# A change to a kernel

A Trainium2 kernel in raw Bass. Each change is traced through the code before it is run; then its result is given, and at the end why.

## The inputs

From the reference program:

~~~python
D_MODEL = 1024
BATCH = 1
SEQ = 512
DEPTH = 2
EPS = 1e-6
N_EVEN = (DEPTH + 1) // 2
N_ODD = DEPTH // 2
A_WIDTH = D_MODEL // 2
A_GROUPS = 8
CONV_A_WIDTH = 31
B_WIDTH = D_MODEL // 2
B_HEADS = 4
B_HEAD_DIM = B_WIDTH // B_HEADS
CHUNK = 128
EVEN_IN = 2 * A_WIDTH + 2 * B_WIDTH
EVEN_MIX = A_WIDTH + B_WIDTH
C_WIDTH = D_MODEL
CONV_C_WIDTH = 3
ODD_IN = 3 * C_WIDTH
PEER_HEADS = 8
N_KEYS = 128
N_EXPERTS = N_KEYS * N_KEYS
D_KEY = 256
D_KEY_HALF = D_KEY // 2
PEER_TOPK = 16
PEER_CHUNK = 128
kernel_name = "hybrid_conv_gmlp_shortconv_peer_adaln"
_drawn_inputs = setup_inputs
def setup_inputs(seed: int = 0) -> dict:
    key = jax.random.key(seed)
    ks = jax.random.split(key, 32)
    f32 = jnp.float32
    nrm = lambda k, shape, s: jax.random.normal(k, shape, f32) * s
    D = D_MODEL
    return {
        "x": nrm(ks[0], (BATCH, SEQ, D), 1.0),
        "c": nrm(ks[1], (BATCH, D), 1.0),
        "mod_w": nrm(ks[2], (DEPTH, D, 6 * D), 0.5 * D ** -0.5),
        "mod_b": nrm(ks[3], (DEPTH, 6 * D), 0.02),
        "norm1_g": 1.0 + nrm(ks[4], (DEPTH, D), 0.02),
        "norm2_g": 1.0 + nrm(ks[5], (DEPTH, D), 0.02),
        "ev_w_in": nrm(ks[6], (N_EVEN, D, EVEN_IN), D ** -0.5),
        "ev_conv_w": nrm(ks[7], (N_EVEN, CONV_A_WIDTH, A_WIDTH), CONV_A_WIDTH ** -0.5),
        "ev_conv_b": nrm(ks[8], (N_EVEN, A_WIDTH), 0.02),
        "ev_cln_g": 1.0 + nrm(ks[9], (N_EVEN, A_WIDTH), 0.02),
        "ev_cln_b": nrm(ks[10], (N_EVEN, A_WIDTH), 0.02),
        "ev_gln_g": 1.0 + nrm(ks[11], (N_EVEN, B_WIDTH), 0.02),
        "ev_gln_b": nrm(ks[12], (N_EVEN, B_WIDTH), 0.02),
        "ev_ws": nrm(ks[13], (N_EVEN, B_HEADS, CHUNK, CHUNK), CHUNK ** -0.5),
        "ev_bs": nrm(ks[14], (N_EVEN, B_HEADS, CHUNK), 0.02),
        "ev_w_out": nrm(ks[15], (N_EVEN, EVEN_MIX, D), EVEN_MIX ** -0.5),
        "od_w_in": nrm(ks[16], (N_ODD, D, ODD_IN), D ** -0.5),
        "od_conv_w": nrm(ks[17], (N_ODD, CONV_C_WIDTH, C_WIDTH), CONV_C_WIDTH ** -0.5),
        "od_w_out": nrm(ks[18], (N_ODD, C_WIDTH, D), C_WIDTH ** -0.5),
        "pk_wq": nrm(ks[19], (DEPTH, D, PEER_HEADS * D_KEY), D ** -0.5),
        "pk_subkeys": nrm(ks[20], (DEPTH, 2, N_KEYS, D_KEY_HALF), D_KEY_HALF ** -0.5),
        "pk_u": nrm(ks[21], (DEPTH, N_EXPERTS, D), D ** -0.5),
        "pk_v": nrm(ks[22], (DEPTH, N_EXPERTS, D), 1.0),
        "final_g": 1.0 + nrm(ks[23], (D,), 0.02),
    }
def setup_inputs(seed=0):
    import zlib
    import numpy as np
    out = dict(_drawn_inputs(seed))
    spreads = {}
    factors = {'ev_cln_g': 3.003,
     'ev_cln_b': 3.17,
     'ev_gln_g': 3.475,
     'ev_gln_b': 3.734,
     'ev_bs': 3.338,
     'final_g': 2.901}
    for name, (base, spread) in spreads.items():
        noise = np.random.default_rng([zlib.crc32(name.encode()), seed]).standard_normal(out[name].shape)
        drawn = base * np.exp(spread * noise) if base else spread * noise
        out[name] = __import__('jax').numpy.asarray(drawn.astype(out[name].dtype))
    for name, factor in factors.items():
        out[name] = (out[name] * factor).astype(out[name].dtype)
    return out
~~~

## The kernel

This version passes the check below. Parts that the changes do not touch are left out, as marked.

~~~python
from contextlib import ExitStack
import numpy as np
import concourse.bass as bass
from concourse import mybir
F32 = mybir.dt.float32
F32R = mybir.dt.float32r
BF16 = mybir.dt.bfloat16
U32 = mybir.dt.uint32
I32 = mybir.dt.int32
ALU = mybir.AluOpType
ACT = mybir.ActivationFunctionType
AX_X = mybir.AxisListType.X
P = 128
D = 1024
KC = D // P
T = 512
EPS = 1e-6
AC = 512 // P
TAPS = 31
HEADS = 8
TOPK = 16
# ... lines 22 to 28 stand in the diff
EVAC = {}
_g = _b = 0
for _name, _n, _banked in [("ev_in", EV_IN, 1), ("ev_out", EV_OUT, 1), ("q0", Q_TILES, 1), ("u0", EXPERT_TILES, 1),
                           ("v0", EXPERT_TILES, 0), ("od_in", OD_IN, 1), ("od_out", OD_OUT, 1), ("q1", Q_TILES, 1),
                           ("u1", EXPERT_TILES, 1), ("v1", EXPERT_TILES, 0)]:
    BASE[_name], EVAC[_name] = _g, _b
    _g += _n
# ... lines 36 to 42 stand in the diff
TAIL_TILES = EXPERT_TILES - TB * TILES_PER_BLOCK - T // GROUP
ROWS = [(a, TOPK // (a + 1)) for a in range(TOPK // 2)]
OFFS = np.cumsum([0] + [n for _, n in ROWS]).tolist()
# ... lines 46 to 58 stand in the diff
        def sem(name):
            return ctx.enter_context(nc.semaphore(name))
        ps = [ctx.enter_context(nc.psum_tensor(f"bank{i}", [P, 512], F32)) for i in range(8)]
        x = sb("x", [P, KC, T])
        h_hi = sb("h_hi", [P, KC, T], F32R)
        h_lo = sb("h_lo", [P, KC, T], F32R)
        w_raw = sb("w_raw", [P, RING, D])
# ... lines 66 to 69 left out
        oh_j = sb("oh_j", [P, 2, GROUP, 3, NK], BF16)
# ... lines 71 to 88 left out
        i_f = sb("i_f", [P, HEADS * TOPK])
        j_f = sb("j_f", [P, HEADS * TOPK])
        gate = sb("gate", [P, HEADS, TOPK])
# ... lines 92 to 98 stand in the diff
        bs = sb("bs", [P, AC, P])
        ones = sb("ones", [P, P])
        ident = sb("ident", [P, P])
# ... lines 102 to 104 left out
        def part(at, *dims):
            n = int(np.prod(dims))
            v = shared[:, at:at + n]
            if len(dims) == 2:
                return v.rearrange("p (a b) -> p a b", a=dims[0])
            if len(dims) == 3:
                return v.rearrange("p (a b c) -> p a b c", a=dims[0], b=dims[1])
            return v
        sq = part(0, KC, T)
        PAD = TAPS - 1
        z = part(0, 4, T)
        a_pad = part(2048, AC, T + PAD + 2)
        conv = part(4224, AC, T)
        v_c = part(6272, AC, T)
        u_c = part(8320, AC, T)
        v_tok = part(10368, AC, T)
        ln_sq = part(12416, AC, T)
# ... lines 122 to 127 stand in the diff
        pick = part(4096, TOPK, NCAND)
        scores = part(8192, TB, 2 * HEADS, NK)
# ... lines 130 to 142 stand in the diff
                 "oh_ready g_mm g_ev p_ready ph_ready pl_ready z_free").split()
        S = {n: sem(n) for n in names}
        def col(name, i):
            return cols[:, COLS[name] + i:COLS[name] + i + 1]
        def modc(l, which, k):
            i = l * 6 * KC + which * KC + k
            return mod[:, i:i + 1]
# ... lines 150 to 177 stand in the diff
                    for s in range(RING):
                        load(i, s)
                def load_products(j4, s):
                    sp.dma_start(act_ring[:, s, :], act_dram[j4 * RING + s]).then_inc(act_ld[s], 16)
                    sp.dma_start(g_ring[:, s, :].rearrange("p (b t) -> p b t", t=HALF),
                                 gate_dram[:, :, j4 * RING + s, :].rearrange("b p t -> p b t")
# ... lines 184 to 200 stand in the diff
                sp.dma_start(out[:, k, :], sq[:, k, :]).then_inc(S["stored"], 16)
            sp.wait_ge(S["stored"], 16 * KC)
        @block.gpsimd
        def _(pool):
            nc.gpsimd.memset(ones[:], 1.0)
            nc.gpsimd.iota(iota_i[:], [[1, P]], base=0, channel_multiplier=0)
            nc.gpsimd.memset(ident[:], 0.0).then_inc(S["pool_chain"], 1)
# ... lines 208 to 214 stand in the diff
                for s in range(RING):
                    pool.wait_ge(S["hi_ready"], i * RING + s + 1)
                    nc.gpsimd.tensor_tensor(w_lo[:, s % 2, :], w_raw[:, s, :], w_hi[:, s % 2, :].bitcast(F32),
                                            ALU.subtract).then_inc(S["lo_ready"], 1)
        @block.scalar
        def _(act):
            chain = [0]
            def link(ins):
                chain[0] += 1
                ins.then_inc(S["act_chain"], 1)
# ... lines 225 to 231 stand in the diff
            def evacuate(grp, s, dst, func, bank, **kw):
                act.wait_ge(S["tile_done"], grp * RING + s + 1)
                nc.scalar.activation(dst, ps[bank][:], func, **kw).then_inc(S["evac"], 1)
# ... lines 235 to 244 stand in the diff
                    return
                for k in range(KC):
                    act.wait_ge(S["t_ready"], n * KC + k + 1)
                    nc.scalar.activation(h_hi[:, k, :], sq[:, k, :], ACT.Identity, bias=shift(k)
                                         ).then_inc(S["hh_ready"], 1)
            def ln_act(m, src, finish):
                act.wait_ge(S["ln_t"], 2 * m + 1)
                for c in range(AC):
                    ins = nc.scalar.activation(ln_sq[:, c, :], src[:, c, :], ACT.Square)
                ins.then_inc(S["ln_sqd"], 1)
                act.wait_ge(S["ln_var"], m + 1)
                nc.scalar.activation(stat[:, 1, :], stat[:, 0, :], ACT.Sqrt).then_inc(S["ln_sd"], 1)
# ... lines 257 to 267 stand in the diff
                    step(base + i, q[:, i, :], ACT.Copy)
                for grp in range(TB * 4):
# ... lines 270 to 274 left out
                def expert_step(grp, s):
                    rounds = grp + l * EXPERT_TILES // RING
                    if not (isinstance(grp, int) and grp == 0 and l == 0):
                        act.wait_ge(act_st[s], rounds * 16)
                    evacuate(grp + first, s, act_ring[:, s, :], ACT.Gelu, s % 2)
                    make_hi(grp + first, s + 2)
                    act.wait_ge(S["evac"], EVAC[f"u{l}"] + grp * RING + s + 1)
                    act.dma_start(act_dram[grp * RING + s], act_ring[:, s, :]).then_inc(act_st[s], 16)
# ... lines 283 to 295 left out
                at = TB * per
                with act.Fori(0, TB) as b:
                    for half in range(2):
                        act.wait_ge(g_st[half], b * 16 + (l * TB + 1) * 16)
                        with act.Fori(0, HALF // GROUP // RING) as r:
                            for s in range(RING):
                                expert_step(b * 4 + half * 2 + r + at, s)
                                for w in range(2):
                                    act.wait_ge(S["g_mm"], b * 32 + r * 8 + (l * 2 * T // GROUP + half * 16 + 2 * s + w + 1))
                                    nc.scalar.copy(
                                        gate_st[:, half, :, bass.ds(r * (RING * GROUP) + (s * GROUP + 4 * w), 4)]
                                        .rearrange("p j t -> p t j"),
                                        ps[2 + w][:].rearrange("p (t j) -> p t j", t=4)).then_inc(S["g_ev"], 1)
                        act.wait_ge(S["g_ev"], b * 32 + (l * 2 * T // GROUP + half * 16 + 16 + 2))
                        act.dma_start(gate_dram[b * 2 + half], gate_st[:, half, :, :]).then_inc(g_st[half], 16)
# ... lines 311 to 315 left out
                def prod_hi(grp, s, head=False):
                    grp, s = grp + s // RING, s % RING
                    act.wait_ge(S["p_ready"], grp * RING + (l * EXPERT_TILES + s + 1))
                    if not head:
                        act.wait_ge(S["tile_done"], (grp + first) * RING + s - 1)
                    nc.scalar.activation(h_hi[:, s % 2, :], prod[:, s % 2, :], ACT.Copy).then_inc(S["ph_ready"], 1)
                prod_hi(0, 0, True)
                last = EXPERT_TILES // RING - 1
# ... lines 324 to 327 left out
                for s in range(RING):
                    if s < RING - 1:
# ... lines 330 to 344 stand in the diff
                step(2 * c, z[:, 2 * (c % 2), :], ACT.Copy)
                step(2 * c + 1, z[:, 2 * (c % 2) + 1, :], ACT.Sigmoid)
# ... lines 347 to 350 left out
            def finish_v():
# ... lines 352 to 354 left out
                for c in range(AC):
                    act.wait_ge(S["v_tr"], c + 1)
                    nc.scalar.copy(v_tok[:, c, :], ps[2 + c % 2][:]).then_inc(S["v_tok_ready"], 1)
            def finish_a():
# ... lines 359 to 361 left out
                for c in range(AC):
                    nc.scalar.activation(h_hi[:, c, :], conv[:, c, :], ACT.Copy).then_inc(S["hh_ready"], 1)
                for c in range(AC):
                    act.wait_ge(S["bout"], c + 1)
# ... lines 366 to 371 stand in the diff
            norm_act(2, lambda k: modc(1, 0, k))
            for c in range(KC):
# ... lines 374 to 379 left out
            for c in range(KC):
                act.wait_ge(S["z_free"], c + 1)
                nc.scalar.activation(h_hi[:, c, :], y_c[:, c, :], ACT.Copy).then_inc(S["hh_ready"], 1)
# ... lines 383 to 387 left out
        def _(dve):
            chain = [0]
            def link(ins, plus=0):
                chain[0] += 1
                ins.then_inc(S["dve_chain"], 1)
                dve.wait_ge(S["dve_chain"], plus + chain[0])
# ... lines 394 to 400 left out
            def norm_dve(n, gain_col, shift):
                dve.wait_ge(S["ssum"], n + 1)
# ... lines 403 to 425 stand in the diff
                dve.wait_ge(S["ln_sd"], m + 1)
                inverse_root()
                for c in range(AC):
                    ins = V.scalar_tensor_tensor(out=src[:, c, :], in0=src[:, c, :], scalar=col(gain_name, c),
                                                 in1=stat[:, 2, :], op0=ALU.mult, op1=ALU.mult)
                ins.then_inc(S["ln_t"], 1)
# ... lines 432 to 438 stand in the diff
                with dve.Fori(0, TB) as b:
                    plus = b * LINKS
# ... lines 441 to 508 left out
                    V.tensor_tensor(gate[:], gate[:], gate_z[:].unsqueeze(2).to_broadcast([P, HEADS, TOPK]),
                                    ALU.mult).then_inc(S["tr_read"], 1)
# ... lines 511 to 537 left out
                def gated(grp, s, head=False):
                    grp, s = grp + s // RING, s % RING
                    dve.wait_ge(act_ld[s], grp * 16 + (l * EXPERT_TILES // RING + 1) * 16)
                    dve.wait_ge(g_ld[s], grp * 16 + (l * EXPERT_TILES // RING + 1) * 16)
                    if not head:
                        dve.wait_ge(S["pl_ready"], grp * RING + (l * EXPERT_TILES + s - 1))
                    V.tensor_tensor(prod[:, s % 2, :], act_ring[:, s, :], g_ring[:, s, :], ALU.mult
                                    ).then_inc(S["p_ready"], 1)
                def prod_lo(grp, s):
                    dve.wait_ge(S["ph_ready"], grp * RING + (l * EXPERT_TILES + s + 1))
                    V.tensor_tensor(h_lo[:, s % 2, :], prod[:, s % 2, :], h_hi[:, s % 2, :].bitcast(F32),
                                    ALU.subtract).then_inc(S["pl_ready"], 1)
# ... lines 550 to 559 stand in the diff
                        gated(last, s + 2)
                dve.wait_ge(S["tile_done"], first + EXPERT_TILES)
                for k in range(KC):
# ... lines 563 to 605 stand in the diff
                                ps[6 + c % 2][:].rearrange("p (n t) -> p n t", t=P),
                                bs[:, c:c + 1, :].to_broadcast([P, T // P, P]), ALU.add).then_inc(S["mixed_read"], 1)
                dve.wait_ge(S["mixed_read"], c + 1)
                V.tensor_tensor(u_c[:, c, :], u_c[:, c, :], z[:, c % 2, :], ALU.mult).then_inc(S["bout"], 1)
            for c in range(KC):
                dve.wait_ge(S["hh_ready"], KC + c + 1)
                src = conv[:, c, :] if c < AC else u_c[:, c - AC, :]
                V.tensor_tensor(h_lo[:, c, :], src, h_hi[:, c, :].bitcast(F32), ALU.subtract
                                ).then_inc(S["hl_ready"], 1)
# ... lines 615 to 620 stand in the diff
            for c in range(KC):
                m = c % 2
                dve.wait_ge(S["evac"], EVAC["od_in"] + 3 * c + 3)
# ... lines 624 to 629 left out
                V.tensor_tensor(y_c[:, c, :], y_c[:, c, :], zc[:, 2, :], ALU.mult).then_inc(S["z_free"], 1)
            dve.wait_ge(S["z_free"], KC)
            for c in range(KC):
                dve.wait_ge(S["hh_ready"], 3 * KC + KC + c + 1)
                V.tensor_tensor(h_lo[:, c, :], y_c[:, c, :], h_hi[:, c, :].bitcast(F32), ALU.subtract
                                ).then_inc(S["hl_ready"], 1)
# ... lines 636 to 640 left out
        def _(pe):
            MM = nc.tensor.matmul
# ... lines 643 to 649 stand in the diff
                o = ps[s % 2][:]
# ... lines 651 to 687 stand in the diff
                    if grp >= 2:
                        pe.wait_ge(S["sc_ev"], l * TB * 4 + grp - 1)
# ... lines 690 to 694 left out
                first, banked = BASE[f"u{l}"] // RING, EVAC[f"u{l}"]
# ... lines 696 to 705 left out
                at = TB * per
# ... lines 707 to 718 left out
                at += T // GROUP // RING
                with pe.Fori(0, EXPERT_TILES // RING - at) as i:
                    for s in range(RING):
                        project(i + (at + first), s, i * RING + (banked + at * RING + s))
                first = BASE[f"v{l}"] // RING
                pe.wait_ge(S["evac"], banked + EXPERT_TILES)
                pe.wait_ge(S["g_ev"], (l + 1) * 2 * T // GROUP + 2)
                def accumulate(grp, s, start, stop):
                    operands_ready(grp + first, s)
                    pe.wait_ge(S["ph_ready"], grp * RING + (l * EXPERT_TILES + s + 1))
                    pe.wait_ge(S["pl_ready"], grp * RING + (l * EXPERT_TILES + s + 1))
                    for k in range(KC):
                        hi = w_hi[:, s % 2, k * P:(k + 1) * P]
                        lo = w_lo[:, s % 2, k * P:(k + 1) * P]
                        MM(ps[k][:], hi, h_hi[:, s % 2, :], start=start, stop=False)
                        MM(ps[k][:], hi, h_lo[:, s % 2, :], start=False, stop=False)
                        ins = MM(ps[k][:], lo, h_hi[:, s % 2, :], start=False, stop=stop)
                    ins.then_inc(S["tile_done"], 1)
                last = EXPERT_TILES // RING - 1
                for s in range(RING):
                    accumulate(0, s, s == 0, False)
                with pe.Fori(1, last) as i:
                    for s in range(RING):
# ... lines 742 to 761 stand in the diff
                    pe.wait_ge(S["v_tok_ready"], c - 1)
                for n in range(T // P):
# ... lines 764 to 770 stand in the diff
                    pe.wait_ge(S["mixed_read"], c - 1)
                for n in range(T // P):
# ... lines 773 to 792 stand in the diff
    import concourse.bacc as bacc
    from concourse.bass_utils import run_bass_kernel_spmd
    a = {n: np.asarray(v) for n, v in inputs.items()}
    def tiles(w, order=None):
        t = w.reshape(KC, P, -1, P).transpose(2, 1, 0, 3)
        return t if order is None else t[order]
# ... lines 799 to 810 left out
    stream = np.empty((TILES, P, D), a["x"].dtype)
    at = 0
    for p in parts:
# ... lines 814 to 820 stand in the diff
        columns(a["c"]), columns(a["mod_b"]), columns(a["norm1_g"]), columns(a["norm2_g"]),
        a["ev_conv_w"][0].reshape(TAPS, AC, P).transpose(2, 1, 0).reshape(P, AC * TAPS),
        columns(a["ev_conv_b"]), columns(a["ev_cln_g"]), columns(a["ev_cln_b"]), columns(a["ev_gln_g"]),
        columns(a["ev_gln_b"]), a["od_conv_w"][0].reshape(3, KC, P).transpose(2, 1, 0).reshape(P, 3 * KC),
# ... lines 825 to 831 stand in the diff
        "ws_in": a["ev_ws"][0].transpose(2, 0, 1),
        "bs_in": np.broadcast_to(a["ev_bs"][0][None], (P, AC, P)),
# ... lines 834 to 839 left out
    act_dram = nc.dram_tensor("act_dram", [EXPERT_TILES, P, T], F32).ap()
    gate_dram = nc.dram_tensor("gate_dram", [T // HALF, P, NK, HALF], F32).ap()
    build(nc, out=out, act_dram=act_dram, gate_dram=gate_dram, **args)
# ... lines 843 to 845 left out
~~~

## The check

Each version is built for the chip and then run in the instruction-level simulator with its race detector on. The run must end, and the outputs must be finite and agree with the reference within bounds. A version can fail by a data race, a semaphore race, a deadlock, NaN or inf, wrong values, a read of memory that it has not written, or a refusal by the build. The simulator fills memory that was never written with NaN and refuses most reads of bytes that still belong to an earlier tile.

## Change 1, to the kernel above

~~~diff
--- before.py
+++ after.py
@@ -22,7 +22,12 @@
 NK = 128
 TB = T // P
 LOWEST = -3.0e38
-MOD_TILES = 2 * 6 * KC
+MOD = 2 * 6 * KC
+MOD_A = 2 * KC
+MOD_B = 4 * KC
+MOD_C = 6 * KC
+MOD_B_RING = 3
+MOD_C_ROUNDS = MOD_C // 2
 EV_IN, EV_OUT, OD_IN, OD_OUT = 16, KC, 3 * KC, KC
 Q_TILES, EXPERT_TILES = 2 * HEADS, NK
 BASE = {}
@@ -36,7 +41,7 @@
     _b += _n * _banked
 TILES = _g
 RING = 4
-assert all(b % RING == 0 for b in BASE.values()) and MOD_TILES % RING == 0
+assert all(b % RING == 0 for b in BASE.values()) and MOD_A % RING == 0
 TILES_PER_BLOCK = 12
 GROUP = 8
 HALF = 64
@@ -46,13 +51,13 @@
 NCAND = OFFS[-1] + TOPK // 2
 COLS = {}
 _c = 0
-for _name, _n in [("c", KC), ("mod_b", MOD_TILES), ("norm1_g", 2 * KC), ("norm2_g", 2 * KC), ("conv_w", AC * TAPS),
+for _name, _n in [("c", KC), ("mod_b", MOD), ("norm1_g", 2 * KC), ("norm2_g", 2 * KC), ("conv_w", AC * TAPS),
                   ("conv_b", AC), ("cln_g", AC), ("cln_b", AC), ("gln_g", AC), ("gln_b", AC),
                   ("od_conv_w", 3 * KC), ("final_g", KC)]:
     COLS[_name] = _c
     _c += _n
 NCOLS = _c
-def build(nc, stream, mod_stream, x_in, cols_in, sk_in, ws_in, bs_in, out, act_dram, gate_dram):
+def build(nc, stream, mod_rows, mod_cols, x_in, c_in, cols_in, sk_in, ws_in, bs_in, out, act_dram, gate_dram):
     with ExitStack() as ctx:
         def sb(name, shape, dt=F32):
             return ctx.enter_context(nc.sbuf_tensor(name, shape, dt))
@@ -92,7 +97,8 @@
         gate_z = sb("gate_z", [P, HEADS])
         cols = sb("cols", [P, NCOLS])
         c_act = sb("c_act", [P, KC])
-        mod = sb("mod", [P, MOD_TILES])
+        c_row = sb("c_row", [P, D])
+        mod = sb("mod", [P, MOD])
         gain = sb("gain", [P, 4, KC])
         sk = sb("sk", [P, 2, 2, NK])
         ws = sb("ws", [P, AC, P])
@@ -122,6 +128,7 @@
         zc = part(0, 4, T)
         m_pad = part(2048, 2, T + 4)
         y_c = part(4096, KC, T)
+        y_slot = part(12416, 2, T)
         q = part(0, Q_TILES, T)
         work = part(0, 2 * HEADS, NK)
         work2 = part(2048, 2 * HEADS, NK)
@@ -130,13 +137,17 @@
         gate_st = part(0, 2, NK, HALF)
         g_ring = part(0, RING, T)
         prod = part(2048, 2, T)
+        mod_c_ring = part(4096, 2, D)
+        mod_b_ring = oh_j[:].rearrange("p a b c d -> p (a b c d)").bitcast(F32).rearrange("p (a b) -> p a b", b=D)
         stat = act_ring
         ld = [sem(f"ld{i}") for i in range(RING)]
         act_st = [sem(f"act_st{i}") for i in range(RING)]
         act_ld = [sem(f"act_ld{i}") for i in range(RING)]
         g_ld = [sem(f"g_ld{i}") for i in range(RING)]
+        mod_b_ld = [sem(f"mod_b_ld{i}") for i in range(MOD_B_RING)]
+        mod_c_ld = [sem(f"mod_c_ld{i}") for i in range(2)]
         g_st = [sem(f"g_st{i}") for i in range(2)]
-        names = ("inputs consts mod_done c_ready mod_ready hi_ready lo_ready tile_done evac hh_ready hl_ready "
+        names = ("inputs c_in consts mod_a_done mod_b_done mod_c_done c_ready mod_ready hi_ready lo_ready tile_done evac hh_ready hl_ready "
                  "x_ready sq_ready ssum var_ready sd_ready t_ready glu_done act_chain dve_chain pool_chain "
                  "ln_mm ln_sqd ln_var ln_sd ln_t ln_out v_tr v_tok_ready mixed mixed_read bout "
                  "top_step out_ready stored sc_mm sc_ev topk exp_in exp_out tr_mm tr_read "
@@ -150,28 +161,33 @@
         block = ctx.enter_context(nc.Block())
         @block.sync
         def _(sp):
-            sp.dma_start(cols[:], cols_in).then_inc(S["inputs"], 16)
-            sp.dma_start(sk[:], sk_in).then_inc(S["inputs"], 16)
-            sp.dma_start(ws[:], ws_in).then_inc(S["inputs"], 16)
-            sp.dma_start(bs[:], bs_in).then_inc(S["inputs"], 16)
-            sp.dma_start(x[:], x_in).then_inc(S["inputs"], 16)
-            def load_mod(grp, s, wait):
+            sp.dma_start(c_row[:], c_in).then_inc(S["c_in"], 16)
+            def load_mod_a(grp, s, wait):
                 if wait:
-                    sp.wait_ge(S["mod_done"], grp * RING + s - RING + 1)
-                sp.dma_start(w_raw[:, s, :], mod_stream[grp * RING + s]).then_inc(ld[s], 16)
+                    sp.wait_ge(S["mod_a_done"], grp * RING + s - RING + 1)
+                sp.dma_start(w_raw[:, s, :], mod_rows[grp * RING + s]).then_inc(ld[s], 16)
             for s in range(RING):
-                load_mod(0, s, False)
-            with sp.Fori(1, MOD_TILES // RING) as i:
-                for s in range(RING):
-                    load_mod(i, s, True)
+                load_mod_a(0, s, False)
+            with sp.Fori(1, MOD_A // RING) as i:
+                for s in range(RING):
+                    load_mod_a(i, s, True)
             def load(grp, s):
                 sp.wait_ge(S["hi_ready"], grp * RING + s - RING + 1)
                 sp.wait_ge(S["lo_ready"], grp * RING + s - RING + 1)
                 sp.dma_start(w_raw[:, s, :], stream[grp * RING + s]).then_inc(ld[s], 16)
             for s in range(RING):
-                sp.wait_ge(S["mod_done"], MOD_TILES - RING + s + 1)
+                sp.wait_ge(S["mod_a_done"], MOD_A - RING + s + 1)
                 sp.dma_start(w_raw[:, s, :], stream[s]).then_inc(ld[s], 16)
-            at = 1
+            at = BASE["ev_out"] // RING + 1
+            with sp.Fori(1, at) as i:
+                for s in range(RING):
+                    load(i, s)
+            for s in range(MOD_B_RING):
+                sp.dma_start(mod_b_ring[:, s, :], mod_cols[s]).then_inc(mod_b_ld[s], 16)
+            for m in range(MOD_B_RING, MOD_B):
+                s = m % MOD_B_RING
+                sp.wait_ge(S["mod_b_done"], m - MOD_B_RING + 1)
+                sp.dma_start(mod_b_ring[:, s, :], mod_cols[m]).then_inc(mod_b_ld[s], 16)
             for l in range(2):
                 first = BASE[f"v{l}"] // RING
                 with sp.Fori(at, first) as i:
@@ -184,17 +200,29 @@
                                  ).then_inc(g_ld[s], 16)
                 for s in range(RING):
                     load(first, s)
-                for r in range(RING):
-                    sp.wait_ge(act_st[r], 16 * (l + 1) * EXPERT_TILES // RING)
                 for r in range(2):
                     sp.wait_ge(g_st[r], 16 * ((l + 1) * T // HALF // 2 + 1))
                 for s in range(RING):
+                    sp.wait_ge(act_st[s], 16 * (l + 1) * EXPERT_TILES // RING)
                     load_products(0, s)
-                with sp.Fori(1, EXPERT_TILES // RING) as i:
+                def expert_loads(i):
                     for s in range(RING):
                         load(i + first, s)
                         sp.wait_ge(S["p_ready"], i * RING + (l * EXPERT_TILES + s - RING + 1))
                         load_products(i, s)
+                rounds = 0
+                if l == 0:
+                    rounds = MOD_C_ROUNDS
+                    for s in range(2):
+                        sp.dma_start(mod_c_ring[:, s, :], mod_rows[MOD_A + s]).then_inc(mod_c_ld[s], 16)
+                    with sp.Fori(1, rounds) as i:
+                        expert_loads(i)
+                        for s in range(2):
+                            sp.wait_ge(S["mod_c_done"], i * 2 + s - 1)
+                            sp.dma_start(mod_c_ring[:, s, :], mod_rows[i * 2 + (MOD_A + s)]
+                                         ).then_inc(mod_c_ld[s], 16)
+                with sp.Fori(max(rounds, 1), EXPERT_TILES // RING) as i:
+                    expert_loads(i)
                 at = first + EXPERT_TILES // RING
             for k in range(KC):
                 sp.wait_ge(S["out_ready"], k + 1)
@@ -208,7 +236,7 @@
             pool.wait_ge(S["pool_chain"], 1)
             nc.gpsimd.affine_select(out=ident[:], in_=ident[:], compare_op=ALU.not_equal, fill=1.0, base=0,
                                     pattern=[[-1, P]], channel_multiplier=1)
-            pool.wait_ge(S["inputs"], 80)
+            pool.wait_ge(S["inputs"], 16 * N_INPUTS)
             nc.gpsimd.affine_select(out=ws[:], in_=ws[:], compare_op=ALU.is_ge, fill=0.0, base=0,
                                     pattern=[[0, AC], [1, P]], channel_multiplier=-1).then_inc(S["consts"], 1)
             with pool.Fori(0, TILES // RING) as i:
@@ -225,7 +253,7 @@
                 act.wait_ge(S["act_chain"], chain[0])
             def make_hi(grp, s, first=False):
                 grp, s = grp + s // RING, s % RING
-                act.wait_ge(ld[s], (grp + MOD_TILES // RING) * 16 + 16)
+                act.wait_ge(ld[s], (grp + MOD_A // RING) * 16 + 16)
                 if not first:
                     act.wait_ge(S["tile_done"], grp * RING + s - 1)
                 nc.scalar.activation(w_hi[:, s % 2, :], w_raw[:, s, :], ACT.Copy).then_inc(S["hi_ready"], 1)
@@ -235,10 +263,14 @@
             def step(g, dst, func, **kw):
                 evacuate(g // RING, g % RING, dst, func, g % 2, **kw)
                 make_hi(g // RING, g % RING + 2)
+            def square(k):
+                nc.scalar.activation(sq[:, k, :], x[:, k, :], ACT.Square).then_inc(S["sq_ready"], 1)
             def norm_act(n, shift):
-                act.wait_ge(S["x_ready"], XR[n])
-                for k in range(KC):
-                    nc.scalar.activation(sq[:, k, :], x[:, k, :], ACT.Square).then_inc(S["sq_ready"], 1)
+                if n not in RESIDUAL:
+                    for k in range(KC):
+                        if n:
+                            act.wait_ge(S["x_ready"], XR[n] - KC + k + 1)
+                        square(k)
                 act.wait_ge(S["var_ready"], n + 1)
                 nc.scalar.activation(stat[:, 1, :], stat[:, 0, :], ACT.Sqrt).then_inc(S["sd_ready"], 1)
                 if shift is None:
@@ -257,11 +289,14 @@
                 act.wait_ge(S["ln_t"], 2 * m + 2)
                 finish()
             def residual_act(name, l):
-                base = BASE[name]
+                base, had = BASE[name], XR[{"ev_out": 0, "od_out": 2}[name]]
                 for k in range(KC):
-                    if k >= 2:
-                        act.wait_ge(S["x_ready"], XR[{"ev_out": 0, "od_out": 2}[name]] + k - 1)
-                    step(base + k, z[:, k % 2, :], ACT.Identity, scale=modc(l, 2, k))
+                    step(base + k, y_slot[:, k % 2, :], ACT.Identity, scale=modc(l, 2, k))
+                    if k:
+                        act.wait_ge(S["x_ready"], had + k)
+                        square(k - 1)
+                act.wait_ge(S["x_ready"], had + KC)
+                square(KC - 1)
             def peer_act(l):
                 base = BASE[f"q{l}"]
                 for i in range(Q_TILES):
@@ -330,15 +365,21 @@
                         prod_hi(last, s + 1)
                     if (last + first) * RING + s + 2 < TILES:
                         make_hi(last + first, s + 2)
+            act.dma_start(cols[:], cols_in).then_inc(S["inputs"], 16)
+            act.dma_start(x[:], x_in).then_inc(S["inputs"], 16)
+            act.dma_start(sk[:], sk_in).then_inc(S["inputs"], 16)
+            act.dma_start(ws[:], ws_in).then_inc(S["inputs"], 16)
+            act.dma_start(bs[:], bs_in).then_inc(S["inputs"], 16)
             for half in range(2):
                 act.sem_inc(g_st[half], 16)
             act.sem_inc(S["g_ev"], 2)
-            act.wait_ge(S["inputs"], 80)
+            act.wait_ge(S["c_in"], 16)
+            nc.scalar.activation(c_row[:], c_row[:], ACT.Silu).then_inc(S["c_ready"], 1)
+            act.wait_ge(S["inputs"], 16 * N_INPUTS)
             nc.scalar.activation(c_act[:], cols[:, COLS["c"]:COLS["c"] + KC], ACT.Silu).then_inc(S["c_ready"], 1)
+            norm_act(0, lambda k: modc(0, 0, k))
             make_hi(0, 0, True)
             make_hi(0, 1, True)
-            act.wait_ge(S["mod_ready"], 1)
-            norm_act(0, lambda k: modc(0, 0, k))
             for c in range(AC):
                 if c >= 2:
                     act.wait_ge(S["glu_done"], c - 1)
@@ -366,6 +407,7 @@
                     nc.scalar.activation(h_hi[:, AC + c, :], u_c[:, c, :], ACT.Copy).then_inc(S["hh_ready"], 1)
             ln_act(0, v_c, finish_v)
             ln_act(1, conv, finish_a)
+            act.wait_ge(S["mod_ready"], 2)
             residual_act("ev_out", 0)
             norm_act(1, lambda k: modc(0, 3, k))
             peer_act(0)
@@ -403,23 +445,25 @@
                 V.tensor_scalar(stat[:, 0, :], ps[5][:], 1.0 / D, EPS, ALU.mult, ALU.add).then_inc(S["var_ready"], 1)
                 dve.wait_ge(S["sd_ready"], n + 1)
                 inverse_root()
-                for k in range(KC):
-                    ins = V.scalar_tensor_tensor(out=sq[:, k, :], in0=x[:, k, :], scalar=gain_col(k),
-                                                 in1=stat[:, 2, :], op0=ALU.mult, op1=ALU.mult)
-                    ins.then_inc(S["t_ready"] if shift else S["out_ready"], 1)
-                if not shift:
-                    return
-                for k in range(KC):
-                    dve.wait_ge(S["hh_ready"], HR[n] + k + 1)
-                    V.scalar_tensor_tensor(out=h_lo[:, k, :], in0=sq[:, k, :], scalar=shift(k),
-                                           in1=h_hi[:, k, :].bitcast(F32), op0=ALU.add, op1=ALU.subtract
-                                           ).then_inc(S["hl_ready"], 1)
-            def ln_dve(m, src, gain_name):
+                for k in range(KC + 2):
+                    if k < KC:
+                        V.scalar_tensor_tensor(out=sq[:, k, :], in0=x[:, k, :], scalar=gain_col(k),
+                                               in1=stat[:, 2, :], op0=ALU.mult, op1=ALU.mult
+                                               ).then_inc(S["t_ready"] if shift else S["out_ready"], 1)
+                    if k >= 2 and shift:
+                        c = k - 2
+                        dve.wait_ge(S["hh_ready"], HR[n] + c + 1)
+                        V.scalar_tensor_tensor(out=h_lo[:, c, :], in0=sq[:, c, :], scalar=shift(c),
+                                               in1=h_hi[:, c, :].bitcast(F32), op0=ALU.add, op1=ALU.subtract
+                                               ).then_inc(S["hl_ready"], 1)
+            def ln_centre(m, src):
                 dve.wait_ge(S["ln_mm"], 2 * m + 1)
                 link(V.tensor_scalar(stat[:, 0, :], ps[4][:], 1.0 / (AC * P), None, ALU.mult))
                 for c in range(AC):
                     ins = V.tensor_tensor(src[:, c, :], src[:, c, :], stat[:, 0, :], ALU.subtract)
                 ins.then_inc(S["ln_t"], 1)
+            def ln_scale(m, src, gain_name):
+                dve.wait_ge(S["ln_t"], 2 * m + 1)
                 dve.wait_ge(S["ln_mm"], 2 * m + 2)
                 V.tensor_scalar(stat[:, 0, :], ps[4][:], 1.0 / (AC * P), EPS, ALU.mult, ALU.add
                                 ).then_inc(S["ln_var"], 1)
@@ -432,7 +476,7 @@
             def residual_dve(name):
                 for k in range(KC):
                     dve.wait_ge(S["evac"], EVAC[name] + k + 1)
-                    V.tensor_tensor(x[:, k, :], x[:, k, :], z[:, k % 2, :], ALU.add).then_inc(S["x_ready"], 1)
+                    V.tensor_tensor(x[:, k, :], x[:, k, :], y_slot[:, k % 2, :], ALU.add).then_inc(S["x_ready"], 1)
             def peer_dve(l):
                 LINKS = 20
                 base = chain[0]
@@ -550,10 +594,21 @@
                 gated(0, 0, True)
                 gated(0, 1, True)
                 last = EXPERT_TILES // RING - 1
-                with dve.Fori(0, last) as i:
+                def products(i):
                     for s in range(RING):
                         prod_lo(i, s)
                         gated(i, s + 2)
+                rounds = 0
+                if l == 0:
+                    rounds = MOD_C_ROUNDS
+                    with dve.Fori(0, rounds) as i:
+                        products(i)
+                        for s in range(2):
+                            dve.wait_ge(mod_c_ld[s], i * 16 + 16)
+                            mod_row_sum(mod_c_ring[:, s, :], mod[:, bass.ds(i * 2 + (MOD - MOD_C + s), 1)]
+                                        ).then_inc(S["mod_c_done"], 1)
+                with dve.Fori(rounds, last) as i:
+                    products(i)
                 for s in range(RING):
                     prod_lo(last, s)
                     if s < 2:
@@ -563,43 +618,58 @@
                     ins = V.scalar_tensor_tensor(out=x[:, k, :], in0=ps[k][:], scalar=modc(l, 5, k), in1=x[:, k, :],
                                                  op0=ALU.mult, op1=ALU.add)
                     ins.then_inc(S["x_ready"], 1)
+            def mod_row_sum(w, dst):
+                return V.scalar_tensor_tensor(out=w, in0=w, scalar=1.0, in1=c_row[:], op0=ALU.mult, op1=ALU.mult,
+                                              accum_out=dst)
+            def add_bias(at, n, src):
+                link(V.tensor_tensor(mod[:, at:at + n], src, cols[:, COLS["mod_b"] + at:COLS["mod_b"] + at + n],
+                                     ALU.add))
+            def norm_gain(n):
+                l, which = n // 2, n % 2
+                at = l * 6 * KC + (1 + 3 * which) * KC
+                name = COLS[("norm1_g", "norm2_g")[which]] + l * KC
+                return V.scalar_tensor_tensor(out=gain[:, n, :], in0=mod[:, at:at + KC], scalar=1.0,
+                                              in1=cols[:, name:name + KC], op0=ALU.add, op1=ALU.mult)
+            dve.wait_ge(S["c_ready"], 1)
+            with dve.Fori(0, MOD_A // RING) as i:
+                for s in range(RING):
+                    dve.wait_ge(ld[s], i * 16 + 16)
+                    mod_row_sum(w_raw[:, s, :], mod[:, bass.ds(i * RING + s, 1)]).then_inc(S["mod_a_done"], 1)
+            dve.wait_ge(S["mod_a_done"], MOD_A)
             dve.wait_ge(S["consts"], 1)
             V.tensor_copy(iota_bf[:], iota_i[:])
             V.tensor_copy(iota_f[:], iota_i[:])
-            dve.wait_ge(S["mod_done"], MOD_TILES)
-            link(V.tensor_tensor(mod[:], ps[4][:, 0:MOD_TILES],
-                                 cols[:, COLS["mod_b"]:COLS["mod_b"] + MOD_TILES], ALU.add))
-            for n in range(4):
-                l, which = n // 2, n % 2
-                at = l * 6 * KC + (1 + 3 * which) * KC
-                name = COLS[("norm1_g", "norm2_g")[which]] + l * KC
-                ins = V.scalar_tensor_tensor(out=gain[:, n, :], in0=mod[:, at:at + KC], scalar=1.0,
-                                             in1=cols[:, name:name + KC], op0=ALU.add, op1=ALU.mult)
-            ins.then_inc(S["mod_ready"], 1)
+            add_bias(0, MOD_A, mod[:, 0:MOD_A])
+            norm_gain(0).then_inc(S["mod_ready"], 1)
             dve.wait_ge(S["mod_ready"], 1)
             norm_dve(0, lambda k: gain[:, 0, k:k + 1], lambda k: modc(0, 0, k))
             dve.wait_ge(S["hl_ready"], KC)
-            V.memset(a_pad[:, :, 0:PAD], 0.0)
-            for c in range(AC):
+            link(V.memset(a_pad[:, :, 0:PAD], 0.0))
+            def convolve(c):
                 dve.wait_ge(S["evac"], 2 * c + 2)
                 V.tensor_tensor(a_pad[:, c, PAD:PAD + T], z[:, 2 * (c % 2), :], z[:, 2 * (c % 2) + 1, :], ALU.mult
                                 ).then_inc(S["glu_done"], 1)
-            dve.wait_ge(S["glu_done"], AC)
-            for c in range(AC):
-                ins = V.tensor_scalar(conv[:, c, :], a_pad[:, c, 0:T], col("conv_w", c * TAPS), col("conv_b", c),
-                                      ALU.mult, ALU.add)
-            link(ins)
-            before = chain[0]
-            with dve.Fori(1, TAPS) as tap:
-                for c in range(AC):
-                    ins = V.scalar_tensor_tensor(out=conv[:, c, :], in0=a_pad[:, c, bass.ds(tap, T)],
-                                                 scalar=cols[:, bass.ds(tap + (COLS["conv_w"] + c * TAPS), 1)],
-                                                 in1=conv[:, c, :], op0=ALU.mult, op1=ALU.add)
-                ins.then_inc(S["dve_chain"], 1)
-                dve.wait_ge(S["dve_chain"], tap + before)
-            chain[0] = before + TAPS - 1
-            ln_dve(0, v_c, "gln_g")
-            ln_dve(1, conv, "cln_g")
+                dve.wait_ge(S["glu_done"], c + 1)
+                link(V.tensor_scalar(conv[:, c, :], a_pad[:, c, 0:T], col("conv_w", c * TAPS), col("conv_b", c),
+                                     ALU.mult, ALU.add))
+                before = chain[0]
+                with dve.Fori(1, TAPS) as tap:
+                    V.scalar_tensor_tensor(out=conv[:, c, :], in0=a_pad[:, c, bass.ds(tap, T)],
+                                           scalar=cols[:, bass.ds(tap + (COLS["conv_w"] + c * TAPS), 1)],
+                                           in1=conv[:, c, :], op0=ALU.mult, op1=ALU.add
+                                           ).then_inc(S["dve_chain"], 1)
+                    dve.wait_ge(S["dve_chain"], tap + before)
+                chain[0] = before + TAPS - 1
+            for c in range(AC - 1):
+                convolve(c)
+            ln_centre(0, v_c)
+            convolve(AC - 1)
+            ln_scale(0, v_c, "gln_g")
+            ln_centre(1, conv)
+            dve.wait_ge(S["mod_b_done"], MOD_B)
+            add_bias(MOD_A, MOD_B, ps[5][:, 0:MOD_B])
+            norm_gain(1).then_inc(S["mod_ready"], 1)
+            ln_scale(1, conv, "cln_g")
             for c in range(AC):
                 dve.wait_ge(S["mixed"], c + 1)
                 V.tensor_tensor(z[:, c % 2, :].rearrange("p (n t) -> p n t", t=P),
@@ -615,6 +685,11 @@
             residual_dve("ev_out")
             norm_dve(1, lambda k: gain[:, 1, k:k + 1], lambda k: modc(0, 3, k))
             peer_dve(0)
+            dve.wait_ge(S["mod_c_done"], MOD_C)
+            add_bias(MOD_A + MOD_B, MOD_C, mod[:, MOD_A + MOD_B:MOD])
+            norm_gain(2)
+            norm_gain(3).then_inc(S["mod_ready"], 1)
+            dve.wait_ge(S["mod_ready"], 3)
             norm_dve(2, lambda k: gain[:, 2, k:k + 1], lambda k: modc(1, 0, k))
             dve.wait_ge(S["hl_ready"], HR[2] + KC)
             link(V.memset(m_pad[:, :, 0:2], 0.0))
@@ -643,7 +718,7 @@
             def operands_ready(grp, s):
                 pe.wait_ge(S["hi_ready"], grp * RING + s + 1)
                 pe.wait_ge(S["lo_ready"], grp * RING + s + 1)
-            def project(grp, s, banked):
+            def project(grp, s, banked, operand=None):
                 operands_ready(grp, s)
                 if banked is not None:
                     pe.wait_ge(S["evac"], banked - 1)
@@ -651,37 +726,42 @@
                 for k in range(KC):
                     hi = w_hi[:, s % 2, k * P:(k + 1) * P]
                     lo = w_lo[:, s % 2, k * P:(k + 1) * P]
+                    if operand is not None:
+                        pe.wait_ge(S["hh_ready"], operand * KC + k + 1)
                     MM(o, hi, h_hi[:, k, :], start=(k == 0), stop=False)
-                    MM(o, hi, h_lo[:, k, :], start=False, stop=False)
-                    ins = MM(o, lo, h_hi[:, k, :], start=False, stop=(k == KC - 1))
+                    MM(o, lo, h_hi[:, k, :], start=False, stop=False)
+                    if operand is not None:
+                        pe.wait_ge(S["hl_ready"], operand * KC + k + 1)
+                    ins = MM(o, hi, h_lo[:, k, :], start=False, stop=(k == KC - 1))
                 ins.then_inc(S["tile_done"], 1)
-            def projections(name, n):
+            def projections(name, n, operand):
                 g, b = BASE[name] // RING, EVAC[name]
-                if b == 0:
-                    for s in range(RING):
-                        project(g, s, None if s < 2 else s)
-                    g, b, n = g + 1, b + RING, n - RING
-                with pe.Fori(0, n // RING) as i:
+                for s in range(RING):
+                    project(g, s, None if b + s < 2 else b + s, operand if s == 0 else None)
+                with pe.Fori(1, n // RING) as i:
                     for s in range(RING):
                         project(i + g, s, i * RING + (b + s))
-            def operand_built(r):
-                pe.wait_ge(S["hh_ready"], (r + 1) * KC)
-                pe.wait_ge(S["hl_ready"], (r + 1) * KC)
+            def projections_and_squares(name, operand, n):
+                g, b = BASE[name] // RING, EVAC[name]
+                for k in range(KC + 2):
+                    if k < KC:
+                        project(g + k // RING, k % RING, b + k, operand if k == 0 else None)
+                    if k >= 2:
+                        square_sum(n, k - 2)
+            def square_sum(n, k):
+                pe.wait_ge(S["sq_ready"], n * KC + k + 1)
+                ins = MM(ps[5][:], ones[:], sq[:, k, :], start=(k == 0), stop=(k == KC - 1))
+                if k == KC - 1:
+                    ins.then_inc(S["ssum"], 1)
             def sum_squares(n):
                 for k in range(KC):
-                    pe.wait_ge(S["sq_ready"], n * KC + k + 1)
-                    ins = MM(ps[5][:], ones[:], sq[:, k, :], start=(k == 0), stop=(k == KC - 1))
-                ins.then_inc(S["ssum"], 1)
-            def ln_sums(m, src):
+                    square_sum(n, k)
+            def ln_sum(src):
                 for c in range(AC):
                     ins = MM(ps[4][:], ones[:], src[:, c, :], start=(c == 0), stop=(c == AC - 1))
                 ins.then_inc(S["ln_mm"], 1)
-                pe.wait_ge(S["ln_sqd"], m + 1)
-                for c in range(AC):
-                    ins = MM(ps[4][:], ones[:], ln_sq[:, c, :], start=(c == 0), stop=(c == AC - 1))
-                ins.then_inc(S["ln_mm"], 1)
             def peer_pe(l):
-                projections(f"q{l}", Q_TILES)
+                projections(f"q{l}", Q_TILES, 2 + 3 * l)
                 pe.wait_ge(S["evac"], EVAC[f"u{l}"])
                 for grp in range(TB * 4):
                     b = grp // 4
@@ -742,20 +822,22 @@
                         accumulate(i, s, False, False)
                 for s in range(RING):
                     accumulate(last, s, False, s == RING - 1)
-            pe.wait_ge(S["c_ready"], 1)
-            with pe.Fori(0, MOD_TILES // RING) as i:
-                for s in range(RING):
-                    pe.wait_ge(ld[s], i * 16 + 16)
-                    for k in range(KC):
-                        ins = MM(ps[4][:, bass.ds(i * RING + s, 1)], w_raw[:, s, k * P:(k + 1) * P],
-                                 c_act[:, k:k + 1], start=(k == 0), stop=(k == KC - 1))
-                    ins.then_inc(S["mod_done"], 1)
+            pe.wait_ge(S["inputs"], 16 * N_INPUTS)
             pe.wait_ge(S["consts"], 1)
             sum_squares(0)
-            operand_built(0)
-            projections("ev_in", EV_IN)
+            projections("ev_in", EV_IN, 0)
             pe.wait_ge(S["evac"], EV_IN)
-            ln_sums(0, v_c)
+            ln_sum(v_c)
+            pe.wait_ge(S["ln_sqd"], 1)
+            ln_sum(ln_sq)
+            pe.wait_ge(S["c_ready"], 2)
+            for m in range(MOD_B):
+                s = m % MOD_B_RING
+                pe.wait_ge(mod_b_ld[s], 16 * (m // MOD_B_RING + 1))
+                for k in range(KC):
+                    ins = MM(ps[5][:, m:m + 1], mod_b_ring[:, s, k * P:(k + 1) * P], c_act[:, k:k + 1],
+                             start=(k == 0), stop=(k == KC - 1))
+                ins.then_inc(S["mod_b_done"], 1)
             for c in range(AC):
                 pe.wait_ge(S["ln_out"], c + 1)
                 if c >= 2:
@@ -764,7 +846,7 @@
                     ins = nc.tensor.transpose(ps[2 + c % 2][:, n * P:(n + 1) * P], v_c[:, c, n * P:(n + 1) * P],
                                               ident[:])
                 ins.then_inc(S["v_tr"], 1)
-            ln_sums(1, conv)
+            ln_sum(conv)
             for c in range(AC):
                 pe.wait_ge(S["v_tok_ready"], c + 1)
                 if c >= 2:
@@ -773,20 +855,18 @@
                     ins = MM(ps[6 + c % 2][:, n * P:(n + 1) * P], v_tok[:, c, n * P:(n + 1) * P], ws[:, c, :],
                              start=True, stop=True)
                 ins.then_inc(S["mixed"], 1)
-            operand_built(1)
-            projections("ev_out", EV_OUT)
-            sum_squares(1)
-            operand_built(2)
+                if c == 1:
+                    pe.wait_ge(S["ln_sqd"], 2)
+                    ln_sum(ln_sq)
+            projections_and_squares("ev_out", 1, 1)
             peer_pe(0)
             sum_squares(2)
-            operand_built(3)
-            projections("od_in", OD_IN)
-            operand_built(4)
-            projections("od_out", OD_OUT)
-            sum_squares(3)
-            operand_built(5)
+            projections("od_in", OD_IN, 3)
+            projections_and_squares("od_out", 4, 3)
             peer_pe(1)
             sum_squares(4)
+N_INPUTS = 5
+RESIDUAL = (1, 3)
 XR = [0, KC, 2 * KC, 3 * KC, 4 * KC]
 HR = [0, 2 * KC, 3 * KC, 5 * KC, 6 * KC]
 def kernel(**inputs):
@@ -814,7 +894,9 @@
         stream[at:at + len(p)].reshape(len(p), P, KC, P)[:] = p
         at += len(p)
     assert at == TILES
-    mod_stream = np.concatenate([tiles(a["mod_w"][l]) for l in range(2)]).reshape(MOD_TILES, P, D)
+    rows = a["mod_w"].transpose(0, 2, 1).reshape(MOD, P, D)
+    mod_rows = np.concatenate([rows[:MOD_A], rows[MOD - MOD_C:]])
+    mod_cols = tiles(a["mod_w"][0])[MOD_A:MOD_A + MOD_B].reshape(MOD_B, P, D)
     def columns(v):
         return v.reshape(-1, P).T
     cols = np.concatenate([
@@ -825,7 +907,9 @@
         columns(a["final_g"])], axis=1)
     arrays = {
         "stream": stream,
-        "mod_stream": mod_stream,
+        "mod_rows": mod_rows,
+        "mod_cols": mod_cols,
+        "c_in": np.broadcast_to(a["c"], (P, D)),
         "x_in": a["x"][0].T.reshape(KC, P, T).transpose(1, 0, 2),
         "cols_in": cols,
         "sk_in": a["pk_subkeys"].transpose(3, 0, 1, 2),
~~~

### Trace

1. Hunks in the diff's order.
 - Constants, signature: `MOD_TILES` becomes `MOD`=96, `MOD_A`=16, `MOD_B`=32, `MOD_C`=48, rings of 3 and 2; new inputs `mod_rows`, `mod_cols`, `c_in`.
 - Buffers: `c_row`, `y_slot` (12416..13440 of `shared`), `mod_c_ring` (4096..6144), `mod_b_ring` over `oh_j`.
 - Semaphores: `mod_b_ld`, `mod_c_ld`, `c_in`, `mod_a/b/c_done`.
 - SP: three modulation streams, `at` = 5, `act_st` waits moved into the slot loop.
 - ACT: `square` split out; `norm_act` waits per chunk; `residual_act` squares as it goes; inputs on ACT's queue.
 - DVE: `norm_dve` interleaved; `ln_dve` split; `convolve` per chunk; row sums, `add_bias`, `norm_gain`.
 - PE: `project` order and waits, `projections_and_squares`, `square_sum` on `ps[5]`, `ln_sum` on `ps[4]`, part B on `ps[5]`.
 - Host: the new arrays.

2. Does `mod_b_ring` fit? `oh_j` has 2*8*3*128 = 6144 bf16, which is 12288 bytes or 3072 fp32, so 3 slots of 1024. Column m of 32 starts a group in bank 5; its `start` clears bits over the whole bank but not data, and earlier columns are already complete, so no sum is lost.

3. Part A: 16 tiles, 4 slots. SP trip i, slot s waits `mod_a_done` >= 4i+s-3, so tile 4 (i=1, s=0) waits for 1 and tile 15 waits for 12. DVE waits `ld[s]` >= 16(i+1). The first stream tile in slot 3 waits `MOD_A - RING + s + 1` = 16. `make_hi` expects `(grp + 4)*16 + 16`, which matches four earlier loads per slot. `c_row` is gated by `c_ready` >= 1, and `c_act` on PE by `c_ready` >= 2.

4. Can SP stall before part B? `load` up to group 4 slot 3 waits hi_ready and lo_ready >= 16, hence the hi of tile 15, built by the evacuation of ev_in tile 13. That does not depend on part B, so the wait is met. Slot m%3 is refilled on `mod_b_done` >= m-2, the tile three back.

5. Part C: round i slot s holds tile 2i+s; SP waits `mod_c_done` >= 2i+s-1, the tile two back. For i=1, s=0 that is 1; for i=23, s=1 it is 46. DVE waits `mod_c_ld[s]` >= 16(i+1). The ring lies inside `gate_st` (0..16384), whose last stores SP has awaited through `g_st`.

6. Layer-norm split. `ln_t` counts 1 centre v, 2 scale v, 3 centre conv, 4 scale conv. PE's `ln_sum(conv)` overwrites `ps[4]` after `ln_out`, which follows `ln_t` 2 and hence DVE's read of the variance, and after `convolve(3)`. The second conv sum waits `ln_sqd` 2 inside the mixing loop at c=1. ACT reaches it after four `v_tok` copies, whose transposes PE has already issued. No cycle.

7. `residual_act`: iteration k runs step(k), then waits `x_ready` >= had+k. Slot k%2 is rewritten by step k+2, after iteration k+1 waited had+k+1, which is the add of chunk k. Square k-1 reads a finished chunk. PE at k=2 runs project(2), then square_sum(0), needing ACT's iteration 1, which needs only tile 1 and the add of chunk 0. At k=9 it needs square 7, made after the loop. `y_slot` overlays `ln_sq`, last read by PE before `ln_mm` 4, and the chain through `ln_t` 4 closes it.

8. Does `sq` overwrite live data in the ev_out squares? `sq` (0..4096) covers `z` and most of `a_pad`, both read by DVE before the first `residual_dve` add that raises `x_ready`. Ordered.

9. `norm_act` for n=2 and n=4. The removed line `act.wait_ge(S["x_ready"], XR[n])` demanded all chunks; now each square waits `XR[n] - KC + k + 1`. For n=2, XR[2]=16, so square 0 waits 9, square 7 waits 16. Chunk data is right: peer_dve(0) raises 9..16 in order.

10. What else rested on the removed wait? At the end of `peer_dve`, DVE runs, for k in 0..7, `V.scalar_tensor_tensor(out=x[:, k, :], in0=ps[k][:], ...)` followed by `ins.then_inc(S["x_ready"], 1)` inside the loop. So `ps[5]` is still unread until the sixth operation, which raises `x_ready` to 14. Meanwhile PE, finished with `accumulate`, goes to `sum_squares(2)`.

11. PE's square_sum(2, 0) waits only `sq_ready` >= 2*8+0+1 = 17, then issues `MM(ps[5][:], ones[:], sq[:, 0, :], start=(k == 0), ...)`. ACT raises 17 after square 0, which waits `x_ready` >= 9. That value follows DVE's read of `ps[0]` alone. Is there another PE wait on DVE? None: `peer_pe` ends in `accumulate(last, ...)`, and `square_sum` has the one wait. Between `peer_act(0)` and `norm_act(2)` ACT has no further wait that would hold square 0.

12. By time: DVE still has five 512-element PSUM operations up to and including `ps[5]`; ACT needs one square of 512 elements before PE may start. PE's overwrite with `start` can land before or during DVE's read of expert output in bank 5. The Trainium skill's PSUM page says the hardware does not arbitrate a TensorE write against a VectorE read of one bank and quadrant. Even without physical coincidence, no semaphore orders the pair.

13. Could n=0, 1 or 3 have the same trouble? For n=0 nothing live is in bank 5. For n=1, bank 5 held part B, read by DVE in `add_bias` before `residual_dve`. For n=3, `ps[5]` held the n=2 sums, already consumed by var. Only n=2 and n=4, after each `peer_dve`, are exposed.

14. `sq` at n=2 overlays `g_ring` and `prod`; their readers finished before `tile_done` reached its final value, which DVE awaited before the first `x_ready`. That overlay is sound, so only the bank is unordered.

15. Weighing: modulation streams, layer norms and residuals close on their counts. The unordered pair on `ps[5]`, a PE write against the DVE read for chunk 5 at the end of the first expert layer, exists on every schedule and the detector should report it before any value comparison. Wrong values would be the consequence if it went unreported. Forecast: a data race.

Verdict before the run: it fails with a data race (chance of passing: 4 in 100).

### Result

The version failed with a data race.

~~~text
PsumBankConflict: PSUM bank conflict (core 0): PE WRITE(bank5) and the earlier DVE READ(bank5) both use PSUM bank 5, partitions 0-31, and nothing orders them: the earlier instruction is DVE instruction #3329 and engine PE is only synchronized with DVE instructions through #3324.
Prior Instruction I-4899 : DVE TensorScalarPtr out=[dt.float32@x_set+2560:[[4096, 128], [1, 512]]] in=[dt.float32@bank5_set:[[512, 128], [1, 512]], dt.float32@mod_set+45:[[96, 128], [1, 1]], dt.float32@x_set+2560:[[4096, 128], [1, 512]]] op0=AluOpType.mult reverse0=False op1=AluOpType.add reverse1=False apply_transpose=False is_tensor_scalar_addr=False is_scalar_tensor_tensor=True is_tensor_tensor_scan=False negate_second_output=False  update:S[x_ready]++1
Current Instruction I-8223 :  PE Matmult wait:S[sq_ready]>=17 out=[dt.float32@bank5_set:[[512, 128], [1, 512]]] in=[dt.float32@shared_set:[[16384, 128], [1, 512]], dt.float32@ones_set:[[128, 128], [1, 128]]] start_tensor_calc=True stop_tensor_calc=False tile_size=(128, 128) tile_position=(0, 0) 
~~~

## Trying a fix

Steps 10 to 12 found this fault. DVE #3324 reads `ps[0]` and raises `x_ready` to 9; #3329, five later, reads bank 5 and raises it to 14. PE's matmul waits only `sq_ready` >= 17. `sum_squares` needs `x_ready` >= `XR[n] - 2`, for n=2 and n=4 alike.

~~~diff
--- before.py
+++ after.py
@@ -755,4 +755,6 @@
                     ins.then_inc(S["ssum"], 1)
             def sum_squares(n):
+                if n:
+                    pe.wait_ge(S["x_ready"], XR[n] - 2)
                 for k in range(KC):
                     square_sum(n, k)
~~~

For n=2 PE now waits for 14 and for n=4 for 30, each raised by DVE's read of `ps[5]`. Those adds need only the finished expert tiles, so no cycle arises, and ACT keeps its waits per chunk. Increments 15 and 16, or 31 and 32, follow on DVE's own queue. What remains is a hidden fault in the second layer; its operand indices 3, 4 and 5 agree with the counts in `HR`. Chance of passing: 88 in 100.

The patched version passed the check.

The pass confirms that a PE wait for `x_ready` 14 and 30 closes the pair in both layers; the patched version was not run on a chip. It cures the fault with the order that bank 5 needs, and ACT keeps its waits per chunk. It gives up the overlap of PE's first square sums with DVE's reads up to `ps[5]`. The forecast's "agree with the counts in `HR`" is false for 4: the `y_c` wait `3 * KC + KC + c + 1` gives that count.

## Why change 1 failed

The deciding rule is in the Trainium skill's PSUM page: a TensorE write and a VectorE read of one bank and quadrant are not arbitrated, so a semaphore has to order them. Before the change, `act.wait_ge(S["x_ready"], XR[n])`, 16 for n=2, covered all eight reads before any square raised `sq_ready`. On a chip (not run) a collision error or a lost expert chunk is likely.

The trace in hindsight. Steps 9 to 12 decided it, and they hold. Step 6 leaned partly on left-out lines for where `ln_out` is raised. The message names only n=2. The like exposure in step 13 for n=4, where square 0 waits for 25, follows from the code; the patched version covers it too, since `sum_squares` serves both layers. The passing run agrees with the closings in steps 2 to 8 and 14 as far as the simulator goes.

To carry over. When a wait for a whole counter is split into per-chunk waits, list everything the full count also protected, here the PSUM banks read by the increments still to come, and check the next writer of each bank against the smaller count.
